# A change to a kernel

A Trainium2 kernel in raw Bass. Each change is traced through the code before it is run; then its result is given, and at the end why.

## The inputs

From the reference program:

~~~python
D_MODEL = 2048
BATCH = 1
SEQ = 256
DEPTH = 1
N_MIXERS = 3
HEAD_DIM = 64
N_HEADS = D_MODEL // HEAD_DIM
BRANCH = N_HEADS * HEAD_DIM
N_KV_A = N_HEADS // 8
KV_A = N_KV_A * HEAD_DIM
WINDOW = 128
BLOCK = 128
NORM_EPS = 1e-6
NEG = -1e30
A_COLS = BRANCH + 2 * KV_A + BRANCH
B_COLS = 4 * BRANCH
C_COLS = 4 * BRANCH + N_HEADS
HEAD_DIM_2 = 128
MOBA_HEADS = 8
MOBA_BLOCK = 256
MOBA_TOPK = 3
DSA_HEADS = 8
IDX_HEADS = 16
IDX_DIM = 64
DSA_TOPK_MAX = 256
D_FF = 4 * D_MODEL
ROPE_THETA = 10000.0
Q_CHUNK = 32
RMS_EPS = 1e-6
MOBA_W = MOBA_HEADS * HEAD_DIM_2
DSA_W = DSA_HEADS * HEAD_DIM_2
IN_SIZES = (3 * MOBA_W, 3 * DSA_W, IDX_HEADS * IDX_DIM, IDX_DIM, IDX_HEADS, D_MODEL, D_MODEL)
D_IN = 3 * MOBA_W + 3 * DSA_W + IDX_HEADS * IDX_DIM + IDX_DIM + IDX_HEADS + 2 * D_MODEL
_drawn_inputs = setup_inputs
def setup_inputs(seed=0):
    out = dict(first_inputs(seed))
    for name, value in second_inputs(seed + 1).items():
        if name != "x":
            out[name + "_2"] = value
    return out
def setup_inputs(seed=0):
    import zlib
    import numpy as np
    out = dict(_drawn_inputs(seed))
    spreads = {}
    factors = {'g_post': 2.715,
     'g_pre_mix_2': 2.948,
     'g_post_mix_2': 65.128,
     'g_pre_ffn_2': 69.134,
     'g_post_ffn_2': 120.921}
    for name, (base, spread) in spreads.items():
        noise = np.random.default_rng([zlib.crc32(name.encode()), seed]).standard_normal(out[name].shape)
        drawn = base * np.exp(spread * noise) if base else spread * noise
        out[name] = __import__('jax').numpy.asarray(drawn.astype(out[name].dtype))
    for name, factor in factors.items():
        out[name] = (out[name] * factor).astype(out[name].dtype)
    return out
~~~

## The kernel

This version passes the check below. Parts that the changes do not touch are left out, as marked.

~~~python
from contextlib import ExitStack
import numpy as np
import concourse.bass as bass
from concourse import mybir
F32 = mybir.dt.float32
F32R = mybir.dt.float32r
ALU = mybir.AluOpType
ACT = mybir.ActivationFunctionType
AX = mybir.AxisListType
P = 128
D = 2048
SEQ = 256
T = SEQ // P
KT = D // P
CH = 512
# ... lines 16 to 18 left out
UPT = KT // KG
# ... lines 20 to 22 left out
DH_A = 64
# ... lines 24 to 27 left out
MASK_W = P + SEQ
# ... lines 29 to 46 left out
PICKED = -3.0e38
PICKED_BELOW = -2.0e38
TURN_KV, TURN_Q, TURN_ZQ, TURN_Z_LAST, TURN_OUT = 0, 1, 2, 8, 9
TURN_QI, TURN_KI, TURN_QI_2, TURN_GRP, TURN_GATE, TURN_YAB, TURN_YAB_LAST = 13, 14, 15, 16, 28, 30, 39
# ... lines 51 to 60 stand in the diff
C_DIST = C_ONE + P
C_CAUSAL = C_DIST + MASK_W
C_SLOPE = C_CAUSAL + MASK_W
C_COS = C_SLOPE + HEADS_A
# ... lines 65 to 68 left out
V_PRE, V_MIX, V_FFN, V_C = 0, KT, 2 * KT, 3 * KT
VECS = 4 * KT
SH1, SC1, GT1, SH2, SC2, GT2 = range(6)
# ... lines 72 to 91 left out
def two_block_kernel(nc, x_in, w_in_a, w_out_a, w_ada, w_in_2, w_moba, w_dsa, w_o, w_ff1, w_ff2,
                     b_ada, g_post, g_post_mix, g_post_ffn, sinks, vecs_in, consts_in, out):
    ctx = ExitStack()
    with ctx:
        def sb(name, shape, dt=F32, on=ctx):
            return on.enter_context(nc.sbuf_tensor(name, shape, dt))
# ... lines 98 to 103 left out
        h_hi = sb("h_hi", [P, KT, SEQ], F32R)
        h_lo = sb("h_lo", [P, KT, SEQ], F32R)
        post_gain = sb("post_gain", [P, D])
        acc_a = sb("acc_a", [P, D])
        acc_b = sb("acc_b", [P, D])
        ada_raw = sb("ada_raw", [P, 2, D // 2])
        consts = sb("consts", [P, CONSTS])
        vecs = sb("vecs", [P, VECS])
        cond = sb("cond", [P, KT])
        pre_gain = sb("pre_gain", [P, KT])
        pre_shift = sb("pre_shift", [P, KT])
# ... lines 115 to 119 left out
        x_rstd = sb("x_rstd", [P, T])
# ... lines 121 to 123 left out
        with ExitStack() as a:
            o_gated_t = sb("o_gated_t", [P, KT, SEQ], on=a)
# ... lines 126 to 135 left out
            z_silu = sb("z_silu", [P, T, CH], on=a)
# ... lines 137 to 145 left out
        with ExitStack() as a:
            sb("pad_o_gated_t", [P, KT, SEQ], on=a)
# ... lines 148 to 184 left out
        ones = consts[:, C_ONE:C_ONE + P]
        banks = [ctx.enter_context(nc.psum_tensor(f"bank{n}", [P, CH], F32)) for n in range(8)]
        PAIR_A, PAIR_B = 0, 1
        pair = [banks[0:2], banks[2:4]]
        SCORES, TURNED, OUTS = 4, 6, 7
# ... lines 190 to 194 left out
        evicted = [[sem(f"evicted_{'ab'[p]}{t}") for t in range(T)] for p in range(2)]
# ... lines 196 to 207 left out
        mod_cols = sem("mod_cols")
        mod_ready = sem("mod_ready")
# ... lines 210 to 225 left out
        h_lo_ready = sem("h_lo_ready")
# ... lines 227 to 247 left out
        z_sig = sem("z_sig")
# ... lines 249 to 282 left out
        f_sq = sem("f_sq")
        f_turned = sem("f_turned")
        f_t_ready = [sem(f"f_t_ready{t}") for t in range(T)]
        f_hi_ready = sem("f_hi_ready")
# ... lines 287 to 292 stand in the diff
        w_oa = w_out_a.rearrange("(k p) n -> p k n", p=P)
        w_2 = w_in_2.rearrange("(k p) n -> p k n", p=P)
        w_m = w_moba.rearrange("(k p) n -> p k n", p=P)
        w_d = w_dsa.rearrange("(k p) n -> p k n", p=P)
# ... lines 297 to 310 left out
        def _(sp):
# ... lines 312 to 316 left out
            def load_chunk(turn, w, col, cols=CH, first=False):
                for s in range(UPT):
                    if first and s == SLOTS:
                        sp.dma_start(consts[:, C_DIST:CONSTS], consts_in[:, C_DIST:CONSTS]).then_inc(consts_loaded, 16)
                    load(turn, s, w[:, KG * s:KG * s + KG, bass.ds(col, cols)], first and s < SLOTS)
# ... lines 322 to 340 left out
            for half in range(2):
                with sp.Fori(0, 2) as b:
                    for part in range(3):
                        load_chunk((b + 2 * half) * 3 + TURN_GRP + part, w_2,
                                   b * CH + (half * 3 + part) * W2)
# ... lines 346 to 366 left out
        def _(pool):
            def init_acc(acc, part, n):
                pool.memset(acc[:, :], 0.0).then_inc(acc_zero, 1)
                pool.wait_ge(acc_zero, n + 1)
                pool.dma_start(acc[0:1, :], b_ada[:, part * D:(part + 1) * D]).then_inc(acc_init[n], 16)
            def load_ada(m, slot, part, k, half, first=False):
                if not first:
                    pool.wait_ge(ada_done, m - 1)
                col = part * D + half * (D // 2)
                pool.dma_start(two(ada_raw[:, slot, :], 1), w_ad[:, bass.ds(k, 1), col:col + D // 2])\
                    .then_inc(ada_loaded[slot], 16)
            def load_tiles(m, part, k, tiles=4, first=False):
                for n in range(2 * tiles):
                    load_ada(m + n, n % 2, part, k + n // 2, n % 2, first and n < 2)
            def bias(i, j):
                pool.wait_ge(s1_masked, i * GROUP_A + j + 1)
                pool.tensor_tensor(bias1[:, j % 2, :], dist8, slope_cur[:, j:j + 1].to_broadcast([P, MASK_W]), ALU.mult)\
                    .then_inc(bias_ready, 1)
            def load_gain(n, g):
# ... lines 386 to 393 stand in the diff
            pool.dma_start(sink[:, :], sinks.partition_broadcast(P)).then_inc(sink_loaded, 16)
            init_acc(acc_a, SC1, 0)
# ... lines 396 to 410 stand in the diff
            pool.wait_ge(h_lo_ready, H_NORM1 + UPT)
            load_gain(1, g_post_mix)
            with pool.Fori(0, 4) as g:
                load_tiles(g * 8 + 64, GT1, g * 4)
            load_tiles(96, SH2, 0)
            pool.wait_ge(gain_ready, 4)
            init_acc(acc_a, SC2, 4)
# ... lines 418 to 421 left out
            pool.wait_ge(mod_ready, 4)
            init_acc(acc_a, GT2, 5)
            pool.wait_ge(h_lo_ready, H_NORM2 + UPT)
            load_gain(2, g_post_ffn)
# ... lines 426 to 428 left out
        def _(act):
# ... lines 430 to 435 left out
            def norm_stats(r, junk):
# ... lines 437 to 445 left out
                act.activation(x_rstd[:, :], x_sq[:, :], ACT.Sqrt).then_inc(x_root, 1)
            def norm_row(r):
                act.wait_ge(rstd_spread, r)
                act.activation(rstd_row[:, :], pair[PAIR_B][0][:, 0:SEQ], ACT.Copy).then_inc(rstd_row_ready, 1)
            def norm_hi(r, s):
                act.wait_ge(n_scaled, UPT * r + s + 1)
                if r and s == 0:
                    act.wait_ge(mod_ready, 2 * r)
                for kk in range(KG):
                    k = KG * s + kk
                    src = norm_tmp[:, s % 2, kk * SEQ:(kk + 1) * SEQ]
                    if r:
                        ins = act.activation(h_hi[:, k, :], src, ACT.Identity, bias=pre_shift[:, k:k + 1])
                    else:
                        ins = act.activation(h_hi[:, k, :], src, ACT.Copy)
                ins.then_inc(h_hi_ready, 1)
# ... lines 462 to 471 left out
            def load_sqrt():
                act.activation(root_one[:, :], ones[:, 0:1], ACT.Sqrt)
# ... lines 474 to 484 left out
            def square_y(p, t, turn, chunk, n, col, scratch):
                chunk_result(t, turn, chunk)
                act.wait_ge(y_squared, n)
                act.activation(scratch[:, :], pair[p][t][:, :], ACT.Square, accum_out=y_sq[:, t, col:col + 1])\
                    .then_inc(y_squared, 1)
            act.dma_start(consts[:, 0:C_DIST], consts_in[:, 0:C_DIST]).then_inc(ident_loaded, 16)
            act.dma_start(vecs[:, :], vecs_in).then_inc(vecs_loaded, 16)
# ... lines 492 to 494 left out
            act.activation(cond[:, :], vecs[:, V_C:V_C + KT], ACT.Sigmoid).then_inc(cond_sig, 1)
# ... lines 496 to 498 left out
            for t in range(T):
                chunk_result(t, TURN_KV, 0)
                kv = pair[PAIR_A][t][:, :]
                act.activation(q1_tok[:, t, :].rearrange("p (h r d) -> p h r d", h=KV_A, r=2),
                               kv[:, 0:KV_COLS].rearrange("p (h d) -> p h d", h=KV_A).unsqueeze(2)
                               .to_broadcast([P, KV_A, 2, DH_A]), ACT.Copy, scale=x_rstd[:, t:t + 1]).then_inc(kv_tok, 1)
                act.activation(v1[:, t, :], kv[:, KV_COLS:2 * KV_COLS], ACT.Copy, scale=x_rstd[:, t:t + 1])\
                    .then_inc(evicted[PAIR_A][t], 1)
            def keep_q1(turn):
                for t in range(T):
                    chunk_result(t, turn, turn)
                    act.activation(q1_tok[:, t, :], pair[PAIR_B][t][:, :], ACT.Copy, scale=x_rstd[:, t:t + 1])\
                        .then_inc(evicted[PAIR_B][t], 1)
            def turn_q1(i):
                act.wait_ge(k1_ready, T)
                for t in range(T):
                    act.wait_ge(evicted[PAIR_A][t], 1)
# ... lines 516 to 524 left out
                act.activation(s1[:, k % 2, 0:P], s1[:, k % 2, 0:P], ACT.Exp, bias=neg_cur[:, k, 0:1], scale=SCALE_A,
                               accum_out=l_cur[:, k, 0:1])
                act.activation(s1[:, k % 2, P:MASK_W], s1[:, k % 2, P:MASK_W], ACT.Exp, bias=neg_cur[:, k, 1:2],
                               scale=SCALE_A, accum_out=l_cur[:, k, 1:2]).then_inc(p1_ready, 1)
# ... lines 529 to 542 stand in the diff
                act.activation(z_silu[:, t, :], pair[PAIR_A][t][:, :], ACT.Sigmoid, scale=x_rstd[:, t:t + 1])\
                    .then_inc(z_sig, 1)
            def keep_og(c):
                for t in range(T):
                    act.wait_ge(og_turned, c * T + T + t + 1)
                    act.activation(o_gated_t[:, bass.ds(c * 4, 4), t * P:t * P + P], two(banks[TURNED + t][:, :], 4),
                                   ACT.Copy).then_inc(og_ready, 1)
# ... lines 550 to 553 left out
                        act.wait_ge(k1_turned, t + 1)
                        act.activation(k1_t[:, :, t * P:t * P + P], two(banks[TURNED + t][:, :], KV_A), ACT.Copy)\
                            .then_inc(k1_ready, 1)
            keep_q1(TURN_Q)
# ... lines 558 to 575 stand in the diff
            round_h(o_gated_t, 0)
            z_sigmoid(last, 1, TURN_Z_LAST)
            round_h(o_gated_t, 1)
            for s in range(UPT):
# ... lines 580 to 586 stand in the diff
                    for k in (6, 7):
                        round_h(o_gated_t, k)
            for n in range(CHUNKS):
                if n:
# ... lines 591 to 624 left out
            def attn2(g, k):
# ... lines 626 to 634 left out
                if k >= 2:
                    act.wait_ge(o2_ready, g * 4 + k - 1)
                    act.activation(o_hi[:, bass.ds(g * 4 + k - 2, 1), :], banks[OUTS][:, 0:SEQ].unsqueeze(1), ACT.Copy)\
                        .then_inc(o2_hi, 1)
            def group_rest(g):
# ... lines 640 to 647 left out
                for t in range(T):
                    chunk_result(t, g * 3 + TURN_GRP + 2, g * 3 + TURN_GRP + 2)
                    act.activation(v2[:, t, :], pair[PAIR_B][t][:, :], ACT.Copy).then_inc(evicted[PAIR_B][t], 1)
# ... lines 651 to 665 left out
            def keep_gate(n, c, turn, chunk):
                dst = (gate_a, gate_b)[n]
                for t in range(T):
                    chunk_result(t, turn, chunk)
                    act.wait_ge(y_tok_ready, c * T + t + 1)
                    act.activation(dst[:, t, :], pair[n][t][:, :], ACT.Sigmoid).then_inc(evicted[n][t], 1)
# ... lines 672 to 714 left out
            def relu(p, c, turn):
                for t in range(T):
                    chunk_result(t, turn, c + CHUNK_FF1)
                    act.wait_ge(f_turned, c * T + t + 1)
                    act.activation(f_tok[:, t, :], pair[p][t][:, :], ACT.Relu).then_inc(evicted[p][t], 1)
# ... lines 720 to 729 left out
            relu(PAIR_A, 0, TURN_FF1)
# ... lines 731 to 746 left out
            relu(PAIR_B, 15, TURN_FF1 + 15)
            def ff2_turn(c, b, last=False):
                for s in range(UPT):
                    if not last or s + AHEAD < UPT:
                        split(c + TURN_FF2, s + AHEAD)
                    if s == 4 and not last:
# ... lines 753 to 767 left out
            ff2_turn(15, 1, last=True)
# ... lines 769 to 775 left out
        def _(dve):
# ... lines 777 to 781 left out
            def add_ada(m, slot, acc, k, half, loads):
# ... lines 783 to 785 left out
                part = acc[:, half * (D // 2):(half + 1) * (D // 2)]
                dve.scalar_tensor_tensor(part, ada_raw[:, slot, :], cond[:, bass.ds(k, 1)], part, ALU.mult, ALU.add)\
                    .then_inc(ada_done, 1)
            def ada(m, n, acc, k):
                add_ada(m + n, n % 2, acc, k, n % 2, (m + n - n % 2) * 8 + 16)
            def y_stats(r):
                dve.wait_ge(y_squared, T * CHUNKS * r + 1)
                dve.tensor_reduce(y_var[:, :], y_sq[:, :, :], AX.X, ALU.add).then_inc(y_stat, 1)
                dve.wait_ge(y_stat, 2 * r - 1)
                dve.tensor_scalar(y_var[:, :], y_var[:, :], 1.0 / D, EPS, ALU.mult, ALU.add).then_inc(y_stat, 1)
            def add_residual(r, y):
                dve.wait_ge(y_root, 2 * r - 1)
# ... lines 798 to 805 stand in the diff
                                                 ALU.mult, ALU.add).then_inc(x_new, 1)
            def norm_stats(r):
                dve.wait_ge(x_squared, T * CHUNKS * (r + 1))
                dve.tensor_reduce(x_sq[:, :], x_sq_part[:, :, :], AX.X, ALU.add).then_inc(x_stat, 1)
                dve.wait_ge(x_stat, X_STATS[r] + 1)
                dve.tensor_scalar(x_sq[:, :], x_sq[:, :], 1.0 / D, EPS, ALU.mult, ALU.add).then_inc(x_stat, 1)
                dve.wait_ge(x_root, r + 1)
                dve.reciprocal(x_rstd[:, :], x_rstd[:, :]).then_inc(x_stat, 1)
# ... lines 814 to 816 left out
                for t in range(T):
                    ins = dve.tensor_scalar(rstd_diag[:, t, :], ident, x_rstd[:, t:t + 1], None, ALU.mult)
                ins.then_inc(x_stat, 1)
            def norm_scale(r, s, gain):
# ... lines 821 to 823 left out
                if s >= 2:
                    dve.wait_ge(h_lo_ready, 2 * UPT * r + s - 1)
                for kk in range(KG):
                    k = KG * s + kk
                    cols = slice(kk * SEQ, (kk + 1) * SEQ)
                    src = banks[SCORES + s % 4][:, cols]
                    if r:
                        ins = dve.scalar_tensor_tensor(norm_tmp[:, s % 2, cols], src, gain[:, k:k + 1], rstd_row[:, :],
                                                       ALU.mult, ALU.mult)
                    else:
                        ins = dve.tensor_scalar(norm_tmp[:, s % 2, cols], src, gain[:, k:k + 1], None, ALU.mult)
                ins.then_inc(n_scaled, 1)
            def norm_lo(r, s):
                dve.wait_ge(h_hi_ready, 2 * UPT * r + s + 1)
                for kk in range(KG):
# ... lines 839 to 841 left out
                    if r:
                        ins = dve.scalar_tensor_tensor(h_lo[:, k, :], src, pre_shift[:, k:k + 1], hi, ALU.add,
                                                       ALU.subtract)
                    else:
                        ins = dve.tensor_tensor(h_lo[:, k, :], src, hi, ALU.subtract)
                ins.then_inc(h_lo_ready, 1)
            def norm_first(r, gain):
                norm_scale(r, 0, gain)
                norm_scale(r, 1, gain)
# ... lines 851 to 853 left out
                norm_scale(r, 2, gain)
                norm_lo(r, 1)
            def norm_turn(r, turn, gain):
                for s in range(UPT):
                    split(turn, s + AHEAD)
                    if s + 3 < UPT:
                        norm_scale(r, s + 3, gain)
                    if s + 2 < UPT:
                        norm_lo(r, s + 2)
            def low_h(src, s, done):
                dve.wait_ge(h_hi_ready, done + s + 1)
                dve.tensor_tensor(h_lo[:, KG * s:KG * s + KG, :], src[:, KG * s:KG * s + KG, :],
                                  h_hi[:, KG * s:KG * s + KG, :].bitcast(F32), ALU.subtract).then_inc(h_lo_ready, 1)
# ... lines 867 to 877 stand in the diff
                part = post_gain[:, q * CH:(q + 1) * CH]
                dve.tensor_tensor(part, banks[bank][:, :], part, ALU.mult).then_inc(gain_ready, 1)
            def chunk_result(t, turn, chunk):
                if t == 0:
# ... lines 882 to 884 left out
            def scale_y(p, t, n, col, y):
                dve.wait_ge(y_squared, n)
                dve.tensor_tensor(y[:, t, col * CH:(col + 1) * CH], pair[p][t][:, :],
                                  post_gain[:, col * CH:(col + 1) * CH], ALU.mult).then_inc(evicted[p][t], 1)
# ... lines 889 to 893 left out
            dve.tensor_tensor(cond[:, :], cond[:, :], vecs[:, V_C:V_C + KT], ALU.mult).then_inc(cond_ready, 1)
            dve.wait_ge(ident_loaded, 16)
            norm_first(0, vecs[:, V_PRE:V_PRE + KT])
            for s in range(AHEAD):
                split(TURN_KV, s)
            norm_turn(0, TURN_KV, vecs[:, V_PRE:V_PRE + KT])
# ... lines 900 to 905 left out
            dve.tensor_scalar(sink_sc[:, :], sink[:, :], 1.0 / SCALE_A, None, ALU.mult).then_inc(sink_scaled, 1)
# ... lines 907 to 912 left out
            def attn1_scores(i, j):
# ... lines 914 to 919 left out
                for t, (c0, c1) in enumerate(((0, P), (P, MASK_W))):
                    ins = dve.tensor_tensor_reduce(s1[:, j % 2, c0:c1], banks[SCORES + j % 2][:, c0:c1],
                                                   bias1[:, j % 2, c0:c1], 1.0, LOWEST, ALU.add, ALU.max,
                                                   m1[:, j % 2, t:t + 1])
                ins.then_inc(s1_masked, 1)
                dve.wait_ge(s1_masked, h + 3)
                dve.tensor_scalar(neg_cur[:, j, :], m1[:, j % 2, :], sink_cur[:, j:j + 1], -SCALE_A, ALU.max, ALU.mult)\
# ... lines 927 to 930 left out
            def attn1_out(i, b):
                dve.wait_ge(o1_ready, i * 2 + b + 1)
                dve.tensor_copy(o[:, :, b * (CH // 2):(b + 1) * (CH // 2)], two(banks[OUTS][:, :])).then_inc(o1_kept, 1)
# ... lines 934 to 938 left out
                if 1 <= k <= GROUP_A:
                    attn1_turned(i, k - 1)
            def sums1(i):
                dve.wait_ge(p1_ready, i * GROUP_A + GROUP_A)
# ... lines 943 to 958 stand in the diff
                for t in range(T):
                    part = o[:, t, :].rearrange("p (j d) -> p j d", d=DH_A)
                    inv = l_cur[:, :, t:t + 1].to_broadcast([P, GROUP_A, DH_A])
                    dve.tensor_tensor(part, part, inv, ALU.mult).then_inc(o_step, 1)
                for t in range(T):
                    dve.wait_ge(o_step, i * T + t + 1)
                    dve.wait_ge(evicted[PAIR_A][t], i + 2)
                    dve.tensor_tensor(z_silu[:, t, :], o[:, t, :], z_silu[:, t, :], ALU.mult).then_inc(o_gated, 1)
            def attn1_slot(i, n, steps, sums, gate):
                if n == UPT:
                    gate_z(i)
                for k, at in enumerate(steps):
                    if at == n:
                        attn1(i, k)
                if n == sums:
                    sums1(i)
                if n == gate:
                    gate_o(i)
            set_heads(0)
            for s in range(UPT):
                split(TURN_Q, s + AHEAD)
                ada(0, s, acc_a, s // 2)
            with dve.Fori(0, CHUNKS - 1) as i:
                for s in range(UPT):
                    split(i * 2 + TURN_ZQ, s + AHEAD)
                    attn1_slot(i, s, STEPS, SLOT_SUMS, SLOT_GATE)
                    ada(i * 16 + 8, s, acc_b, i * 4 + s // 2)
                for s in range(UPT):
                    split(i * 2 + TURN_ZQ + 1, s + AHEAD)
                    attn1_slot(i, UPT + s, STEPS, SLOT_SUMS, SLOT_GATE)
                    ada(i * 16 + 16, s, acc_a, i * 4 + 4 + s // 2)
                set_heads(i + 1)
            last = CHUNKS - 1
            for s in range(UPT):
                split(TURN_Z_LAST, s + AHEAD)
                attn1_slot(last, s, STEPS_LAST, SUMS_LAST, GATE_LAST)
                ada(56, s, acc_b, 12 + s // 2)
# ... lines 996 to 998 left out
            for n in range(CHUNKS):
                for s in range(UPT):
                    split(TURN_OUT + n, s + AHEAD)
                    if n == 0:
                        if s + 2 < 6:
                            low_h(o_gated_t, s + 2, H_OUT)
                        attn1_slot(last, UPT + s, STEPS_LAST, SUMS_LAST, GATE_LAST)
                        if UPT + s == TURN_LAST:
                            for k in (6, 7):
                                low_h(o_gated_t, k, H_OUT)
                for t in range(T):
                    scale_y((n + 1) % 2, t, n * T + t + 2, n, y1)
            for t in range(T):
                dve.wait_ge(evicted[PAIR_A][t], 7)
# ... lines 1013 to 1018 stand in the diff
                cols = heads * 2 * half
                cos = consts[:, cos0 + t * half:cos0 + (t + 1) * half]
                sin = consts[:, sin0 + t * half:sin0 + (t + 1) * half]
                xin = src.rearrange("p (h r d) -> p h r d", h=heads, r=2)
                ra = rope_a[:, 0:cols].rearrange("p (h r d) -> p h r d", h=heads, r=2)
                rb = rope_b[:, 0:cols].rearrange("p (h r d) -> p h r d", h=heads, r=2)
# ... lines 1025 to 1028 left out
                for r in range(2):
                    dve.tensor_tensor(ra[:, :, r, :], xin[:, :, r, :], wide(cos), ALU.mult)
                for r in range(2):
                    ins = dve.tensor_tensor(rb[:, :, r, :], xin[:, :, 1 - r, :], wide(sin), ALU.mult)
                ins.then_inc(evicted[p][t], 1)
                dve.wait_ge(evicted[p][t], use + 1)
                rows = dst.rearrange("p (h r d) -> p h r d", h=heads * copies, r=2)
                for c in range(copies):
                    for r in range(2):
                        ins = dve.tensor_tensor(rows[:, c * heads:(c + 1) * heads, r, :], ra[:, :, r, :], rb[:, :, r, :],
                                                (ALU.subtract, ALU.add)[r])
                ins.then_inc(rot_ready, 1)
            def index_add(h):
# ... lines 1042 to 1044 left out
                for t, (c0, c1) in enumerate(((0, P), (P, MASK_W))):
                    base = (score if h else causal)[:, c0:c1]
                    ins = dve.scalar_tensor_tensor(score[:, c0:c1], s2[:, h % 2, c0:c1], w_idx[:, t, h:h + 1], base,
                                                   ALU.mult, ALU.add)
                ins.then_inc(i_added, 1)
            def top_round(r):
                if r:
                    dve.wait_ge(top_step, 2 * r)
                for t, (c0, c1) in enumerate(((0, P), (P, MASK_W))):
                    ins = dve.max(top8[:, t, :], score[:, c0:c1])
                ins.then_inc(top_step, 1)
                dve.wait_ge(top_step, 2 * r + 1)
                for t, (c0, c1) in enumerate(((0, P), (P, MASK_W))):
                    ins = dve.match_replace(score[:, c0:c1], top8[:, t, :], score[:, c0:c1], PICKED)
                ins.then_inc(top_step, 1)
            norm_turn(1, TURN_QI, pre_gain)
            for n, turn in enumerate((TURN_QI, TURN_KI, TURN_QI_2)):
# ... lines 1062 to 1065 left out
                for t in range(T):
                    chunk_result(t, turn, turn)
                    if turn == TURN_KI:
                        ki = pair[PAIR_B][t]
                        dve.tensor_scalar(w_idx[:, t, :], ki[:, IDX_DIM:KI_COLS], IDX_SCALE, None, ALU.mult)\
                            .then_inc(w_idx_ready, 1)
                        rope(ki[:, 0:IDX_DIM], rot[:, t, 0:2 * IDX_DIM], PAIR_B, t, 6, n, 1, IDX_DIM // 2, C_COSI, C_SINI,
                             2)
                    else:
                        rope(pair[PAIR_A][t][:, :], rot[:, t, :], PAIR_A, t, 7 + n // 2, n, CH // IDX_DIM, IDX_DIM // 2,
                             C_COSI, C_SINI)
            dve.wait_ge(w_idx_ready, T)
            def rope_chunk(p, turn, use, n):
                for t in range(T):
                    chunk_result(t, turn, turn)
                    rope(pair[p][t][:, :], rot[:, t, :], p, t, use, n, 4, DH_2 // 2, C_COS, C_SIN)
            def attn2(g, k):
                h = g * 4 + k
                if 1 <= k <= 4:
# ... lines 1085 to 1088 left out
                    dve.tensor_scalar(s2[:, b, 0:P], s2[:, b, 0:P], l2_inv[:, 0:1], None, ALU.mult)
                    dve.tensor_scalar(s2[:, b, P:MASK_W], s2[:, b, P:MASK_W], l2_inv[:, 1:2], None, ALU.mult)\
                        .then_inc(p2_normed, 1)
                if k < 4:
# ... lines 1093 to 1096 left out
                    for t, (c0, c1) in enumerate(((0, P), (P, MASK_W))):
                        ins = dve.tensor_tensor_reduce(s2[:, k % 2, c0:c1], banks[SCORES + k % 2][:, c0:c1],
                                                       mask_cur[:, c0:c1], 1.0, LOWEST, ALU.add, ALU.max,
                                                       m2[:, k % 2, t:t + 1])
                    ins.then_inc(s2_masked, 1)
                    dve.wait_ge(s2_masked, h + 1)
                    dve.tensor_scalar(m2[:, k % 2, :], m2[:, k % 2, :], -SCALE_2, None, ALU.mult).then_inc(neg2_ready, 1)
                if k >= 2:
                    dve.wait_ge(o2_hi, h - 1)
                    dve.tensor_tensor(o_lo[:, bass.ds(h - 2, 1), :], banks[OUTS][:, 0:SEQ].unsqueeze(1),
                                      o_hi[:, bass.ds(h - 2, 1), :].bitcast(F32), ALU.subtract).then_inc(o2_kept, 1)
            def group_rest(g, with_top=False):
# ... lines 1109 to 1112 left out
                rope_chunk(PAIR_B, g * 3 + TURN_GRP, g * 2 + 7, g * 2 + 3)
                for s in range(UPT):
# ... lines 1115 to 1117 left out
                    if s % 2:
                        ada(g * 8 + 64, s // 2, acc_a, g * 4 + s // 4)
                dve.wait_ge(qk_turned, g * 2 * T + T)
                rope_chunk(PAIR_A, g * 3 + TURN_GRP + 1, g + 9, g * 2 + 4)
                for s in range(UPT):
# ... lines 1123 to 1125 left out
                    if s % 2:
                        ada(g * 8 + 64, 4 + s // 2, acc_a, g * 4 + 2 + s // 4)
# ... lines 1128 to 1144 left out
            dve.tensor_scalar(score[:, :], score[:, :], PICKED_BELOW, MASKED, ALU.is_gt, ALU.mult).then_inc(mask_ready, 1)
            dve.wait_ge(mask_ready, 2)
            dve.tensor_tensor(masks[:, 1, :], score[:, :], causal, ALU.add).then_inc(mask_ready, 1)
# ... lines 1148 to 1153 left out
            for s in range(UPT):
# ... lines 1155 to 1157 left out
                ada(96, s, acc_b, s // 2)
            dve.wait_ge(acc_init[4], 16)
            def gate_y(c):
                for t in range(T):
                    dve.wait_ge(y_turned, c * T + t + 1)
                    dve.wait_ge(evicted[PAIR_A][t], c * 2 + 14)
# ... lines 1164 to 1166 left out
                    dve.tensor_tensor(y_tok[:, t, :], pair[PAIR_A][t][:, :], gate_a[:, t, :], ALU.mult)\
                        .then_inc(evicted[PAIR_A][t], 1)
                for t in range(T):
                    chunk_result(t, c * 3 + TURN_YAB, c * 4 + CHUNK_YAB + 1)
                    dve.wait_ge(evicted[PAIR_B][t], c * 2 + 16)
                    dve.tensor_tensor(gate_b[:, t, :], pair[PAIR_B][t][:, :], gate_b[:, t, :], ALU.mult)\
                        .then_inc(evicted[PAIR_B][t], 1)
                for t in range(T):
                    dve.wait_ge(evicted[PAIR_A][t], c * 2 + 15)
                    dve.wait_ge(evicted[PAIR_B][t], c * 2 + 17)
                    dve.tensor_tensor(y_tok[:, t, :], y_tok[:, t, :], gate_b[:, t, :], ALU.add).then_inc(y_tok_ready, 1)
            with dve.Fori(0, CHUNKS - 1) as c:
                for s in range(UPT):
                    split(c * 3 + TURN_YAB, s + AHEAD)
                    if s % 2:
                        ada(c * 12 + 104, s // 2, acc_a, c * 2 + s // 4)
                gate_y(c)
                for part in range(2):
                    for s in range(UPT):
                        split(c * 3 + TURN_YAB + 1 + part, s + AHEAD)
                        if s % 2:
                            ada(c * 12 + 108 + part * 4, s // 2, acc_b, c * 4 + 4 + part * 2 + s // 4)
            for s in range(UPT):
# ... lines 1190 to 1192 left out
                if s % 2:
                    ada(140, s // 2, acc_a, 6 + s // 4)
            gate_y(CHUNKS - 1)
            dve.wait_ge(gain_ready, 4)
            for n in range(CHUNKS):
                for s in range(UPT):
# ... lines 1199 to 1202 left out
                    if n < 2:
                        ada(144 + 8 * n, s, acc_a, 8 + 4 * n + s // 2)
                for t in range(T):
                    scale_y(n % 2, t, (CHUNKS + n) * T + t + 2, n, y2)
            for t in range(T):
                dve.wait_ge(evicted[PAIR_A][t], 23)
# ... lines 1209 to 1214 stand in the diff
                for t in range(T):
                    dve.wait_ge(evicted[p][t], use + 1)
                    dve.tensor_tensor(f_tok[:, t, :], f_tok[:, t, :], f_tok[:, t, :], ALU.mult).then_inc(f_sq, 1)
            def keep_f(c):
                dve.wait_ge(f_turned, c * T + 2 + T)
                dve.tensor_copy(f_t[:, bass.ds(c * 4, 4), P:SEQ], two(banks[OUTS][:, :], 4)).then_inc(f_t_ready[1], 1)
            norm_turn(2, TURN_FF1, pre_gain)
            square(PAIR_A, 23)
            dve.wait_ge(acc_init[5], 16)
            with dve.Fori(0, 7) as it:
                for b in range(2):
                    for s in range(UPT):
# ... lines 1227 to 1229 left out
                        if s in (1, 6):
                            n = 2 * b + s // 6
                            ada(it * 4 + 160, n, acc_a, it * 2 + b)
# ... lines 1233 to 1237 left out
            for s in range(UPT):
                split(TURN_FF2 - 1, s + AHEAD)
                if s < 4:
                    ada(188, s, acc_a, 14 + s // 2)
# ... lines 1242 to 1249 left out
            square(PAIR_B, 32)
            def ff2_turn(c, b, last=False):
                for s in range(UPT):
                    if not last or s + AHEAD < UPT:
                        split(c + TURN_FF2, s + AHEAD)
                    if s == 4 and not last:
# ... lines 1256 to 1268 left out
            ff2_turn(15, 1, last=True)
            dve.wait_ge(gain_ready, 8)
            for n, (t, c) in enumerate(LAST_BANKS):
                dve.wait_ge(y_squared, 2 * T * CHUNKS + n + 2)
                dve.tensor_tensor(y2[:, t, c * CH:(c + 1) * CH], banks[t * CHUNKS + c][:, :],
                                  post_gain[:, c * CH:(c + 1) * CH], ALU.mult).then_inc(y_scaled, 1)
# ... lines 1275 to 1278 left out
        def _(pe):
# ... lines 1280 to 1283 left out
            def unit(turn, s, hi, lo, k0, p, use, first, last, cols=CH):
                pe.wait_ge(lo_ready, unit_of(turn, s) + 1)
                for t in range(T):
                    if first and not (isinstance(use, int) and use == 0):
                        pe.wait_ge(evicted[p][t], use)
                    for kk in range(KG):
                        w = slice(kk * CH, kk * CH + cols)
                        mm = three(pair[p][t][:, 0:cols], hi[:, k0 + kk, t * P:(t + 1) * P],
                                   lo[:, k0 + kk, t * P:(t + 1) * P], w_hi[:, s % SLOTS, w], w_lo[:, s % SLOTS, w],
                                   first and kk == 0, last and kk == KG - 1)
                    if last and t == 0:
                        mm.then_inc(front_done, 1)
                mm.then_inc(mm_done, 1)
            def chunk_unit(turn, s, p, use, h=None, cols=CH):
                if h is not None:
                    pe.wait_ge(h_lo_ready, h + s + 1)
                unit(turn, s, h_hi, h_lo, KG * s, p, use, s == 0, s == UPT - 1, cols)
            def turn_rows(src, t, n, dst, ready):
                for b in range(n):
                    ins = pe.transpose(dst[:, b * P:(b + 1) * P], src[:, t, b * P:(b + 1) * P], ident)
                ins.then_inc(ready, 1)
            def norm_turned(r, s):
                if r:
                    pe.wait_ge(x_new, ((r - 1) * CHUNKS + KG * s * P // CH + 1) * T)
                else:
# ... lines 1309 to 1316 stand in the diff
                        ins = pe.transpose(banks[SCORES + s % 4][:, kk * SEQ + t * P:kk * SEQ + (t + 1) * P],
                                           x[:, t, k * P:(k + 1) * P], ident)
# ... lines 1319 to 1343 stand in the diff
                    .then_inc(mod_rows, 1)
            for credit in (og_turned, y_turned, f_turned):
                pe.sem_inc(credit, T)
            pe.wait_ge(ident_loaded, 16)
            norm_turn(0, TURN_KV, PAIR_A, 0, H_NORM0)
            for s in range(UPT):
                chunk_unit(TURN_Q, s, PAIR_B, 0)
# ... lines 1351 to 1354 left out
            def turn_q1(i):
                pe.wait_ge(og_ready, i * T + T)
                for t in range(T):
                    pe.wait_ge(evicted[PAIR_B][t], i + 1)
                    turn_rows(q1_tok, t, 4, banks[TURNED + t], q1_turned)
            def attn1(i, k):
# ... lines 1361 to 1369 left out
                if k >= 2:
# ... lines 1371 to 1374 left out
                    out0 = banks[OUTS][:, (j % 4) * DH_A:(j % 4 + 1) * DH_A]
                    out1 = banks[OUTS][:, CH // 2 + (j % 4) * DH_A:CH // 2 + (j % 4 + 1) * DH_A]
                    pe.matmul(out0, p1_t[:, 0:P], v1_cur[:, 0, :], start=True, stop=True)
                    pe.matmul(out1, p1_t[:, P:SEQ], v1_cur[:, 0, :], start=True, stop=False)
                    ins = pe.matmul(out1, p1_t[:, SEQ:MASK_W], v1_cur[:, 1, :], start=False, stop=True)
                    if j % 4 == 3:
                        ins.then_inc(o1_ready, 1)
                if 1 <= k <= GROUP_A:
                    pe.wait_ge(p1_ready, i * GROUP_A + k)
                    for b in range(3):
                        ins = pe.transpose(banks[TURNED][:, b * P:(b + 1) * P],
                                           s1[:, (k - 1) % 2, b * P:(b + 1) * P], ident)
                    ins.then_inc(p1_turned, 1)
            def turn_og(c):
                for t in range(T):
# ... lines 1390 to 1396 stand in the diff
                        attn1(i, k)
                if n == turn:
                    turn_og(i)
            pe.wait_ge(k1_ready, T)
            with pe.Fori(0, CHUNKS - 1) as i:
                for s in range(UPT):
                    chunk_unit(i * 2 + TURN_ZQ, s, PAIR_A, i + 1)
                    attn1_slot(i, s, STEPS, SLOT_TURN)
                for s in range(UPT):
                    chunk_unit(i * 2 + TURN_ZQ + 1, s, PAIR_B, i + 1)
                    attn1_slot(i, UPT + s, STEPS, SLOT_TURN)
            last = CHUNKS - 1
            for s in range(UPT):
                chunk_unit(TURN_Z_LAST, s, PAIR_A, CHUNKS)
                attn1_slot(last, s, STEPS_LAST, TURN_LAST)
            for n in range(CHUNKS):
                for s in range(UPT):
                    chunk_unit(TURN_OUT + n, s, (n + 1) % 2, CHUNKS + (n + 1) // 2, H_OUT)
                    if n == 0:
                        attn1_slot(last, UPT + s, STEPS_LAST, TURN_LAST)
# ... lines 1417 to 1432 left out
            norm_turn(1, TURN_QI, PAIR_A, 7, H_NORM1)
            for s in range(UPT):
                chunk_unit(TURN_KI, s, PAIR_B, 6, None, KI_COLS)
            for s in range(UPT):
                chunk_unit(TURN_QI_2, s, PAIR_A, 8)
# ... lines 1438 to 1446 left out
            def attn2(g, k):
                h = g * 4 + k
                if k < 4:
                    if k == 0:
                        pe.wait_ge(qk_ready, (g + 1) * 2 * T)
                        for t in range(T):
                            pe.wait_ge(evicted[PAIR_B][t], g * 2 + 9)
                    bank = banks[SCORES + k % 2]
                    pe.matmul(bank[:, 0:P], q2_t[:, k, 0:P], k2_t[:, k, 0:P], start=True, stop=True)
                    pe.matmul(bank[:, P:MASK_W], q2_t[:, k, P:SEQ], k2_t[:, k, :], start=True, stop=True)\
                        .then_inc(s2_ready, 1)
                if k >= 2:
# ... lines 1459 to 1461 left out
                    pe.matmul(banks[OUTS][:, 0:SEQ], v2[:, 0, head], p2_t[:, 0:SEQ], start=True, stop=False)
                    pe.matmul(banks[OUTS][:, P:SEQ], v2[:, 1, head], p2_t[:, SEQ:MASK_W], start=False, stop=True)\
                        .then_inc(o2_ready, 1)
                if 1 <= k <= 4:
                    pe.wait_ge(p2_normed, h)
                    for b in range(3):
                        ins = pe.transpose(banks[TURNED][:, b * P:(b + 1) * P], s2[:, (k - 1) % 2, b * P:(b + 1) * P],
                                           ident)
                    ins.then_inc(p2_turned, 1)
            def group_rest(g):
                for s in range(UPT):
                    chunk_unit(g * 3 + TURN_GRP + 1, s, PAIR_A, g + 9)
# ... lines 1474 to 1476 left out
                for s in range(UPT):
                    chunk_unit(g * 3 + TURN_GRP + 2, s, PAIR_B, g * 2 + 8)
# ... lines 1479 to 1485 left out
            for s in range(UPT):
                chunk_unit(TURN_GRP, s, PAIR_B, 7)
# ... lines 1488 to 1493 left out
            with pe.Fori(1, 4) as g:
                attn2_turn(g - 1, g * 3 + TURN_GRP, PAIR_B, g * 2 + 7)
                group_rest(g)
            attn2_turn(3, TURN_GATE, PAIR_A, 13)
            pe.wait_ge(o2_kept, 2 * HEADS_2 + 1)
            for s in range(UPT):
                chunk_unit(TURN_GATE + 1, s, PAIR_B, 15)
                if s < 4:
                    rows(96, s, SCORES + s)
            def out_units(c):
                for s in range(UPT):
                    p = s // (UPT // 2)
                    at = s % (UPT // 2)
# ... lines 1507 to 1568 left out
            for t in range(T):
                pe.wait_ge(evicted[PAIR_A][t], 31)
# ... lines 1571 to 1574 left out
            for t in range(T):
                pe.wait_ge(evicted[PAIR_B][t], 33)
# ... lines 1577 to 1590 left out
def kernel(x, g_pre, g_post, w_in_a, w_out_a, sinks_a, w_in_b, w_out_b, w_in_c, b_f_c, w_out_c, c_2,
# ... lines 1592 to 1595 left out
    def columns(v):
        return np.asarray(v).reshape(KT, P).T
# ... lines 1598 to 1623 left out
~~~

## The check

Each version is built for the chip and then run in the instruction-level simulator with its race detector on. The run must end, and the outputs must be finite and agree with the reference within bounds. A version can fail by a data race, a semaphore race, a deadlock, NaN or inf, wrong values, a read of memory that it has not written, or a refusal by the build. The simulator fills memory that was never written with NaN and refuses most reads of bytes that still belong to an earlier tile.

## Change 1, to the kernel above

~~~diff
--- before.py
+++ after.py
@@ -51,10 +51,10 @@
 TURN_WO, TURN_FF1, TURN_FF2, TURNS = 40, 44, 60, 76
 CHUNK_GATE, CHUNK_YAB, CHUNK_WO, CHUNK_FF1 = 28, 30, 44, 48
 CHUNKS = D // CH
-STEPS = (2, 3, 4, 5, 7, 8, 9, 10, 11, 12)
-SLOT_SUMS, SLOT_GATE, SLOT_TURN = 13, 14, 15
-STEPS_LAST = (1, 2, 3, 4, 5, 6, 7, 8, 9, 9)
-SUMS_LAST, GATE_LAST, TURN_LAST = 10, 10, 11
+STEPS = (2, 3, 4, 5, 6, 7, 8, 9, 10, 11)
+SLOT_SUMS, SLOT_GATE, SLOT_TURN = 10, 12, 14
+STEPS_LAST = (2, 3, 4, 5, 6, 7, 8, 9, 10, 10)
+SUMS_LAST, GATE_LAST, TURN_LAST = 10, 11, 12
 INDEX_AT = {1: (0, 1, 2), 2: (3, 4, 5), 3: (6, 7), 5: (8, 9, 10), 6: (11, 12, 13), 7: (14, 15)}
 C_ID = 0
 C_ONE = C_ID + P
@@ -287,6 +287,8 @@
         f_lo_ready = sem("f_lo_ready")
         stored = sem("stored")
         H_NORM0, H_OUT, H_NORM1, H_WO, H_NORM2 = range(0, 5 * UPT, UPT)
+        def mod_bank(r):
+            return pair[(PAIR_B, PAIR_A)[r - 1]][1]
         X_STATS = (0, 3, 7)
         LAST_BANKS = [(t, half * KG + c) for half in range(2) for t in range(T) for c in range(KG)]
         w_a = w_in_a.rearrange("(k p) n -> p k n", p=P)
@@ -386,8 +388,9 @@
                 pool.dma_start(post_gain[:, :], g.partition_broadcast(P)).then_inc(gain_loaded[n], 16)
             def ada_and_bias(i, m, part, k, slots, steps):
                 for n in slots:
-                    at = n % UPT
-                    load_ada(m + at, at % 2, part, k + at // 2, at % 2)
+                    if n - slots[0] < UPT:
+                        at = n % UPT
+                        load_ada(m + at, at % 2, part, k + at // 2, at % 2)
                     for j in range(GROUP_A):
                         if steps[j] == n + 1:
                             bias(i, j)
@@ -396,15 +399,15 @@
             init_acc(acc_b, SH1, 1)
             pool.wait_ge(x_loaded[CHUNKS - 1], 16)
             load_tiles(0, SC1, 0, first=True)
-            pool.wait_ge(h_lo_ready, H_NORM0 + UPT)
-            load_gain(0, g_post)
             pool.wait_ge(consts_loaded, 16)
             with pool.Fori(0, CHUNKS - 1) as i:
                 pool.wait_ge(heads_cur, i + 1)
                 ada_and_bias(i, i * 16 + 8, SH1, i * 4, range(UPT), STEPS)
                 ada_and_bias(i, i * 16 + 16, SC1, i * 4 + 4, range(UPT, 2 * UPT), STEPS)
             pool.wait_ge(heads_cur, CHUNKS)
-            ada_and_bias(CHUNKS - 1, 56, SH1, 12, range(UPT), STEPS_LAST)
+            ada_and_bias(CHUNKS - 1, 56, SH1, 12, range(2 * UPT), STEPS_LAST)
+            pool.wait_ge(h_lo_ready, H_NORM0 + UPT)
+            load_gain(0, g_post)
             pool.wait_ge(mod_ready, 2)
             init_acc(acc_a, GT1, 2)
             init_acc(acc_b, SH2, 3)
@@ -529,14 +532,16 @@
             def sink_share(i):
                 act.wait_ge(l1_step, i * 3 + 1)
                 act.activation(sink_e[:, :, :], sink_e[:, :, :], ACT.Exp).then_inc(sink_exp, 1)
-            def attn1_slot(i, n, steps, sums):
-                if n == 0:
+            def attn1_slot(i, n, steps, sums, turn):
+                if n == 1:
                     turn_q1(i)
                 for k, at in enumerate(steps):
                     if at == n:
                         attn1(i, k)
                 if n == sums:
                     sink_share(i)
+                if n == turn + 1:
+                    keep_og(i)
             def z_sigmoid(c, t, turn):
                 chunk_result(t, turn, turn)
                 act.wait_ge(og_turned, c * T + t + 1)
@@ -558,18 +563,17 @@
             with act.Fori(0, CHUNKS - 1) as i:
                 for s in range(UPT):
                     split(i * 2 + TURN_ZQ, s + AHEAD)
-                    attn1_slot(i, s, STEPS, SLOT_SUMS)
+                    attn1_slot(i, s, STEPS, SLOT_SUMS, SLOT_TURN)
                 for t in range(T):
                     z_sigmoid(i, t, i * 2 + TURN_ZQ)
                 for s in range(UPT):
                     split(i * 2 + TURN_ZQ + 1, s + AHEAD)
-                    attn1_slot(i, UPT + s, STEPS, SLOT_SUMS)
+                    attn1_slot(i, UPT + s, STEPS, SLOT_SUMS, SLOT_TURN)
                 keep_q1(i * 2 + TURN_ZQ + 1)
-                keep_og(i)
             last = CHUNKS - 1
             for s in range(UPT):
                 split(TURN_Z_LAST, s + AHEAD)
-                attn1_slot(last, s, STEPS_LAST, SUMS_LAST)
+                attn1_slot(last, s, STEPS_LAST, SUMS_LAST, UPT * 2)
             z_sigmoid(last, 0, TURN_Z_LAST)
             act.wait_ge(mm_done, TURN_OUT * UPT)
             act.wait_ge(og_ready, T * CHUNKS)
@@ -580,7 +584,7 @@
                 split(TURN_OUT, s + AHEAD)
                 if s + 2 < 6:
                     round_h(o_gated_t, s + 2)
-                attn1_slot(last, UPT + s, STEPS_LAST, SUMS_LAST)
+                attn1_slot(last, UPT + s, STEPS_LAST, SUMS_LAST, UPT * 2)
                 if UPT + s == TURN_LAST:
                     keep_og(last)
                     act.wait_ge(og_ready, T * (CHUNKS + 1))
@@ -798,8 +802,6 @@
                 dve.reciprocal(y_rstd[:, :], y_rstd[:, :]).then_inc(y_root, 1)
                 dve.wait_ge(y_root, 2 * r)
                 for c in range(CHUNKS):
-                    if c == 2 and r <= 2:
-                        read_scale(r)
                     for t in range(T):
                         piece = x[:, t, c * CH:(c + 1) * CH]
                         dve.scalar_tensor_tensor(piece, y[:, t, c * CH:(c + 1) * CH], y_rstd[:, t:t + 1], piece,
@@ -867,11 +869,11 @@
             def read_scale(r):
                 dve.wait_ge(mod_cols, 2 * r - 1)
                 gain = (V_MIX, V_FFN)[r - 1]
-                dve.scalar_tensor_tensor(pre_gain[:, :], banks[OUTS][:, 0:KT], 1.0, vecs[:, gain:gain + KT], ALU.add,
+                dve.scalar_tensor_tensor(pre_gain[:, :], mod_bank(r)[:, 0:KT], 1.0, vecs[:, gain:gain + KT], ALU.add,
                                          ALU.mult).then_inc(mod_ready, 1)
             def read_shift(r):
                 dve.wait_ge(mod_cols, 2 * r)
-                dve.tensor_copy(pre_shift[:, :], pair[PAIR_B][1][:, 0:KT]).then_inc(mod_ready, 1)
+                dve.tensor_copy(pre_shift[:, :], mod_bank(r)[:, KT:2 * KT]).then_inc(mod_ready, 1)
             def gate_gain(n, q, bank):
                 dve.wait_ge(gain_loaded[n + 1], 16)
                 dve.wait_ge(mod_rows, 4 * n + q + 1)
@@ -943,16 +945,16 @@
                 dve.tensor_tensor(sink_e[:, :, :], neg_cur[:, :, :],
                                   sink_raw_cur[:, :].unsqueeze(2).to_broadcast([P, GROUP_A, T]), ALU.add)\
                     .then_inc(l1_step, 1)
+            def gate_z(i):
+                for t in range(T):
+                    dve.wait_ge(z_sig, i * T + t + 1)
+                    dve.scalar_tensor_tensor(z_silu[:, t, :], pair[PAIR_A][t][:, :], x_rstd[:, t:t + 1], z_silu[:, t, :],
+                                             ALU.mult, ALU.mult).then_inc(evicted[PAIR_A][t], 1)
+            def gate_o(i):
                 dve.wait_ge(sink_exp, i + 1)
                 dve.tensor_tensor(l_cur[:, :, :], l_cur[:, :, :], sink_e[:, :, :], ALU.add).then_inc(l1_step, 1)
                 dve.wait_ge(l1_step, i * 3 + 2)
                 dve.reciprocal(l_cur[:, :, :], l_cur[:, :, :]).then_inc(l1_step, 1)
-            def gate_z(i):
-                for t in range(T):
-                    dve.wait_ge(z_sig, i * T + t + 1)
-                    dve.scalar_tensor_tensor(z_silu[:, t, :], pair[PAIR_A][t][:, :], x_rstd[:, t:t + 1], z_silu[:, t, :],
-                                             ALU.mult, ALU.mult).then_inc(evicted[PAIR_A][t], 1)
-            def gate_o(i):
                 attn1_out(i, 1)
                 dve.wait_ge(o1_kept, i * 2 + 3)
                 dve.wait_ge(l1_step, i * 3 + 3)
@@ -1013,6 +1015,7 @@
                 dve.wait_ge(evicted[PAIR_B][t], 6)
             y_stats(1)
             add_residual(1, y1)
+            read_scale(1)
             norm_stats(1)
             norm_first(1, pre_gain)
             def rope(src, dst, p, t, use, n, heads, half, cos0, sin0, copies=1):
@@ -1209,6 +1212,7 @@
                 dve.wait_ge(evicted[PAIR_B][t], 25)
             y_stats(2)
             add_residual(2, y2)
+            read_scale(2)
             norm_stats(2)
             norm_first(2, pre_gain)
             def square(p, use):
@@ -1309,8 +1313,6 @@
                     pe.wait_ge(x_loaded[KG * s * P // CH], 16)
                 if s >= 4:
                     pe.wait_ge(n_scaled, UPT * r + s - 3)
-                if r and s == 3:
-                    pe.wait_ge(mod_ready, 2 * r - 1)
                 for kk in range(KG):
                     for t in range(T):
                         k = KG * s + kk
@@ -1319,25 +1321,31 @@
                 ins.then_inc(n_turned, 1)
             def norm_turn(r, turn, p, use, h):
                 if r:
-                    columns(acc_a, (64, 160)[r - 1], banks[OUTS])
+                    units, cols = (64, 160)[r - 1], mod_bank(r)
+                    columns(acc_a, units, cols, 0, 12, 0)
                 for s in range(4):
                     norm_turned(r, s)
+                    if r and s == 1:
+                        columns(acc_a, units, cols, 12, KT, 0)
                 if r:
+                    columns(acc_b, units, cols, 0, 4, KT)
                     pe.wait_ge(x_stat, X_STATS[r] + 4)
                     for t in range(T):
                         ins = pe.matmul(pair[PAIR_B][0][:, t * P:(t + 1) * P], ones, rstd_diag[:, t, :],
                                         start=True, stop=True)
                     ins.then_inc(rstd_spread, 1)
-                    columns(acc_b, (64, 160)[r - 1], pair[PAIR_B][1])
+                    columns(acc_b, units, cols, 4, KT, KT)
                 for s in range(UPT):
                     chunk_unit(turn, s, p, use, h)
                     if s + 4 < UPT:
                         norm_turned(r, s + 4)
-            def columns(acc, units, bank):
+            def columns(acc, units, bank, k0, k1, at):
                 pe.wait_ge(ada_done, units)
-                for k in range(KT):
-                    ins = pe.matmul(bank[:, k:k + 1], acc[:, k * P:(k + 1) * P], ones[:, 0:1], start=True, stop=True)
-                ins.then_inc(mod_cols, 1)
+                for k in range(k0, k1):
+                    ins = pe.matmul(bank[:, at + k:at + k + 1], acc[:, k * P:(k + 1) * P], ones[:, 0:1],
+                                    start=True, stop=True)
+                if k1 == KT:
+                    ins.then_inc(mod_cols, 1)
             def rows(units, q, bank):
                 pe.wait_ge(ada_done, units)
                 pe.matmul(banks[bank][:, :], ones, acc_a[:, q * CH:(q + 1) * CH], start=True, stop=True)\
@@ -1390,7 +1398,7 @@
                     pe.wait_ge(o_gated, c * T + t + 1)
                     turn_rows(z_silu, t, 4, banks[TURNED + t], og_turned)
             def attn1_slot(i, n, steps, turn):
-                if n == 0:
+                if n == 1:
                     turn_q1(i)
                 for k, at in enumerate(steps):
                     if at == n:
~~~

### Trace

1. The diff in order.
 - Constants: `STEPS`, `SLOT_*` and the `_LAST` tables are retimed.
 - `mod_bank(r)`: r=1 gives `pair[PAIR_B][1]` (bank 3), r=2 gives `pair[PAIR_A][1]` (bank 1).
 - Pool: `ada_and_bias` loads only the first UPT slots, the last call covers `range(2 * UPT)`, and `load_gain(0, g_post)` moves later.
 - ACT: `turn_q1` moves to slot 1 and `keep_og` to slot `turn + 1`.
 - DVE: `read_scale` moves after `add_residual` and reads `mod_bank`; `read_shift` reads columns KT to 2·KT of the same bank; part of `sums1` moves to `gate_o`.
 - PE: the wait on `mod_ready` at s=3 goes; `columns` is split into ranges on one bank; `turn_q1` moves to slot 1.

2. Sizes. A SCORES bank holds KG·SEQ columns and `norm_tmp` takes KG rows of SEQ, which with CH=512 gives KG=2, UPT=8, KT=16. The tables carry ten steps, k=0..9, for GROUP_A=8 heads.

3. Pool. Does every head still get its bias? The test is `steps[j] == n + 1`. For STEPS, j=0 fires at n=1, j=6 at n=7 (first call), j=7 at n=8 (second call). For STEPS_LAST, j=7 has step 9, so n=8, which `range(2 * UPT)` reaches. With `n - slots[0] < UPT`, that last call loads n=0..7 only, units 56..63, and DVE `ada(56, s, ...)` consumes eight. In the loop the load at n=8 is unit i·16+16 and waits for `ada_done` i·16+15, which DVE reaches by slot 7, before it needs bias 7 at slot 9. No cycle.

4. The post gain. `load_gain(0, g_post)` now follows the biases of the last chunk. Its consumer, `scale_y` in the out loop, is later, and its wait for `gain_loaded[0]` is not printed. The move delays a DMA behind nothing that depends on it.

5. Attention, middle trip i=1. Exps use steps 2..9; `sums1` at slot 10 waits for `p1_ready` 16, the eighth head's. ACT `sink_share` at slot 10 waits for `l1_step` 4, which `sums1` gives. DVE `gate_o` at slot 12 waits for `sink_exp` 2, then `l1_step` 5 and 6, which its own add and reciprocal supply. `attn1_out(i, 1)` waits for `o1_ready` 4, issued on PE by k=9 at slot 11. PE turns at slot 14 after `o_gated`; ACT `keep_og` at slot 15 waits for that. ACT has issued that slot's split before blocking, and PE unit 14 needs only earlier splits. No cycle is found.

6. TURNED banks. PE `turn_q1(i)` at slot 1 writes banks 6 and 7 after `og_ready` i·T+T. `keep_og(i - 1)` now increments before `keep_q1`, and PE still waits for `evicted[PAIR_B][t]` i+1 before reading `q1_tok`. The first scores come at slot 2, after `turn_q1`.

7. The last chunk: steps end at 10, sums 10, gate 11, turn 12. The ACT argument `UPT * 2` makes `n == 17`, never met, so `keep_og(last)` runs only through `UPT + s == TURN_LAST`, s=4. `low_h` covers 2..5 at s=0..3 and 6, 7 at s=4. PE unit 4 of TURN_OUT needs rows up to 4, then `turn_og`, `keep_og`, `round_h` 6 and 7, `low_h`; unit 6 follows. That chain closes.

8. The removed wait `pe.wait_ge(mod_ready, 2 * r - 1)` at s=3 guarded bank SCORES+3 = 7 = OUTS, which held the scale columns. They no longer live there, so its removal leaves OUTS safe.

9. Do the first columns in bank 3 overwrite an output chunk still being read? For r=1, chunk n=2 sits in PAIR_B; `scale_y` for n=2 reads it after ACT's square. PE issues `columns(acc_a, units, cols, 0, 12, 0)` with only `ada_done` 64. DVE's order is `scale_y` for n=2, then `split(TURN_OUT + 3, s + AHEAD)`, and PE's later units of that turn wait for `lo_ready`. If that increment is on the DVE split (its lines are left out), it closes this; the Trainium skill's VectorE page has an unheld DVE op start only after the previous one drains. For r=2 chunk 2 sits in PAIR_A, the same way.

10. Later overwrites of `mod_bank`. For r=2, the first FF1 chunk goes to PAIR_A, the mod bank itself. `chunk_unit` at s=0 waits for `h_lo_ready`; that needs `norm_lo(2, 0)`, then `norm_hi`, which waits for `mod_ready` 4, given by `read_shift`. Both reads precede the write. For r=1, TURN_KI comes after all of TURN_QI, which needs the same chain.

11. Scale and shift now share one bank. Does a PE write of shift columns meet DVE's read of scale columns? PE order for r=1:
 - acc_a columns 0..11;
 - `norm_turned` 0 and 1 (`x_new` ≥ 2), then acc_a 12..15, whose last matmul does `ins.then_inc(mod_cols, 1)`;
 - `norm_turned` 2 and 3 (KG·s·P//CH = 1, so `x_new` ≥ 4);
 - `columns(acc_b, units, cols, 0, 4, KT)`, writing bank 3 columns 16..19;
 - only then `pe.wait_ge(x_stat, X_STATS[r] + 4)`.

 DVE order: `add_residual` raises `x_new` to 8, then `read_scale(1)` waits for `mod_cols` 1 and reads `mod_bank(r)[:, 0:KT]`, bank 3.

12. What orders the two? PE's four writes need `x_new` 4 and `ada_done`, both met while DVE still works on chunks 2 and 3. DVE's read needs `mod_cols` 1, incremented before those writes. Neither waits for the other: `mod_cols` reaches 2 only after k1=KT of acc_b, and `x_stat` comes from `norm_stats`, after `read_scale`, but PE waits for it only after the four writes. The remaining twelve columns are ordered by it. The bytes differ (0..15 against 16..19), but the bank and all four quadrants are the same. The Trainium skill's PSUM page states that a TensorE write and a VectorE read of one bank and quadrant collide even at disjoint columns, and that guarding must be by bank.

13. How close in time? After `x_new` 4, DVE has four 512-column ops before the read, while PE has eight fp32 transposes and four one-column matmuls. These are of similar length, so overlap is plausible but not certain. For r=2 the same pattern falls on bank 1. Before the change, scale was in OUTS and shift in bank 3, so this pair did not exist.

14. Weighing: the retimed attention, the bias loop and the bank reuse all close on printed waits or queue order. The unordered pair in step 12 is the one fault found, met first in `norm_turn(1, ...)`. Data values would stay right without a collision, so the doubt is whether the detector judges by bank order or by actual overlap. The forecast is a PSUM bank conflict between `columns(acc_b, ..., 0, 4, KT)` and `read_scale`.

Verdict before the run: it fails with a data race (chance of passing: 40 in 100).

### Result

The version failed with a data race.

~~~text
PsumBankConflict: PSUM bank conflict (core 0): DVE READ(bank3) and the earlier PE WRITE(bank3) both use PSUM bank 3, partitions 0-31, and nothing orders them: the earlier instruction is PE instruction #1644 and engine DVE is only synchronized with PE instructions through #1632.
Prior Instruction I-8054 :  PE Matmult out=[dt.float32@bank3_set+19:[[512, 128], [1, 1]]] in=[dt.float32@consts_set+128:[[1440, 128], [1, 1]], dt.float32@acc_b_set+384:[[2048, 128], [1, 128]]] start_tensor_calc=True stop_tensor_calc=True tile_size=(128, 128) tile_position=(0, 0) 
Current Instruction I-4771 : DVE TensorScalarPtr wait:S[mod_cols]>=1 out=[dt.float32@pre_gain_set:[[16, 128], [1, 16]]] in=[dt.float32@bank3_set:[[512, 128], [1, 16]], 1, dt.float32@vecs_set+16:[[64, 128], [1, 16]]] op0=AluOpType.add reverse0=False op1=AluOpType.mult reverse1=False apply_transpose=False is_tensor_scalar_addr=False is_scalar_tensor_tensor=True is_tensor_tensor_scan=False negate_second_output=False  update:S[mod_ready]++1
Prior Instruction Traceback:
  File 
~~~

## Trying a fix

Step 12 found this pair. `bank3_set+19` is the fourth shift column of `columns(acc_b, units, cols, 0, 4, KT)`, PE #1644; `read_scale(1)` knows PE only through #1632, by `mod_cols` 1. The repair must place that write after the read, and `mod_ready` 2·r-1 signals exactly that read.

~~~diff
--- before.py
+++ after.py
@@ -1329,4 +1329,5 @@
                         columns(acc_a, units, cols, 12, KT, 0)
                 if r:
+                    pe.wait_ge(mod_ready, 2 * r - 1)
                     columns(acc_b, units, cols, 0, 4, KT)
                     pe.wait_ge(x_stat, X_STATS[r] + 4)
~~~

The wait puts every shift column behind the scale read, on bank 3 for r=1 and bank 1 for r=2. No cycle follows: `read_scale` needs `mod_cols` 2·r-1, which PE raises earlier, and `read_shift`, the next increment of `mod_ready`, needs `mod_cols` 2·r from after the wait. The remaining risk is code the run had not reached, mainly the second block's use of bank 1; its printed order looks closed. Chance of passing: 88 in 100.

The patched version passed the check.

The pass confirms that `mod_ready` 2·r-1 closes the race for both values of r; the patched version was not run on a chip. It gives up one overlap: the four early acc_b columns no longer run while DVE finishes `add_residual`. "The repair must place that write after the read" is too strong, since a separate bank for the shift columns would also part the two engines. One line covers both banks.

## Why change 1 failed

The message and the Trainium skill's PSUM page give the rule: two engines are kept apart by bank and quadrant, not by address. Before the change the scale columns lay in `banks[OUTS]` and the shift columns in `pair[PAIR_B][1]`, so the two never shared a bank. By that page a chip raises `PSUM_COLLISION`, and colliding reads mostly return wrong data, when the accesses coincide; whether they would here depends on timing.

The trace in hindsight. The forecast was right, and steps 11 and 12 decided it. The message settles step 14's doubt whether the detector "judges by bank order or by actual overlap": it objects because "nothing orders them", so step 13's timing estimate was not needed.

Step 9 misstates the VectorE page: there it is a held op that starts only when every earlier Vector instruction has finished, and an op that is not held may start earlier. The failure does not turn on it. Step 9 also rested on left-out lines, the DVE split and its `lo_ready` increment, and the `gain_loaded[0]` wait of step 4 is not printed. So step 14 says too much when it has the bank reuse close on "printed waits or queue order".

The failing run stopped before step 13's r=2 case on bank 1. The patched version runs through it and passes, with the same wait in place.

To carry over. When a change packs two PSUM results that different waits release into one bank, check that every access to a quadrant of that bank by one engine is ordered against each access to the same quadrant by another, even where the columns are disjoint.
